# A change to a kernel

A Trainium2 kernel in raw Bass. Each change is traced through the code before it is run; then its result is given, and at the end why.

## The inputs

From the reference program:

~~~python
D_MODEL = 1024
BATCH = 1
SEQ = 512
DEPTH = 2
RMS_EPS = 1e-6
ROPE_THETA = 500000.0
HEAD_DIM = 64
ROPE_DIMS = HEAD_DIM // 4
Q_BLOCK = 128
NEG_INF = -1e30
MLSTM_HEADS = 4
MLSTM_HEAD_DIM = D_MODEL // 2 // MLSTM_HEADS
MLSTM_W = MLSTM_HEADS * MLSTM_HEAD_DIM
MLSTM_CHUNK = 64
CONV_WIDTH = 4
DIFF_HEADS = 4
DIFF_HEAD_DIM = D_MODEL // 2 // DIFF_HEADS // 2
DIFF_W = DIFF_HEADS * 2 * DIFF_HEAD_DIM
NSA_HEADS = D_MODEL // HEAD_DIM
NSA_KV_HEADS = 4
NSA_HEAD_DIM = HEAD_DIM
NSA_Q_W = NSA_HEADS * NSA_HEAD_DIM
NSA_KV_W = NSA_KV_HEADS * NSA_HEAD_DIM
CMP_BLOCK = 32
CMP_STRIDE = 16
CMP_HIDDEN = 256
SEL_BLOCK = 64
N_SEL = 6
N_LOCAL = 2
WINDOW = 256
NSA_Q_BLOCK = 32
FORCE_SCORE = 1e4
FFN_HIDDEN = -(-8 * D_MODEL // (3 * 256)) * 256
EVEN_SPLITS = (2 * MLSTM_W, MLSTM_W, MLSTM_W, MLSTM_HEADS, MLSTM_HEADS, DIFF_W, DIFF_W, DIFF_W)
ODD_SPLITS = (NSA_Q_W,) + (NSA_KV_W,) * 6 + (3 * NSA_HEADS,)
kernel_name = "hybrid_mlstm_diffattn_nsa_swiglu"
~~~

The reference program's inputs, by name, type and shape:

~~~text
x: float32 [1, 512, 1024]
l0_mix_norm: float32 [1024]
l0_w_in: float32 [1024, 3592]
l0_conv_w: float32 [4, 1024]
l0_b_igate: float32 [4]
l0_b_fgate: float32 [4]
l0_mlstm_norm: float32 [4, 128]
l0_lam_q1: float32 [64]
l0_lam_k1: float32 [64]
l0_lam_q2: float32 [64]
l0_lam_k2: float32 [64]
l0_diff_norm: float32 [4, 128]
l0_w_out: float32 [1024, 1024]
l0_ffn_norm: float32 [1024]
l0_w_gate: float32 [1024, 2816]
l0_w_up: float32 [1024, 2816]
l0_w_down: float32 [2816, 1024]
l1_mix_norm: float32 [1024]
l1_w_in: float32 [1024, 2608]
l1_cmp_pos_k: float32 [32, 64]
l1_cmp_w1_k: float32 [2048, 256]
l1_cmp_w2_k: float32 [256, 64]
l1_cmp_pos_v: float32 [32, 64]
l1_cmp_w1_v: float32 [2048, 256]
l1_cmp_w2_v: float32 [256, 64]
l1_b_gate: float32 [16, 3]
l1_w_out: float32 [1024, 1024]
l1_ffn_norm: float32 [1024]
l1_w_gate: float32 [1024, 2816]
l1_w_up: float32 [1024, 2816]
l1_w_down: float32 [2816, 1024]
final_norm: float32 [1024]
~~~

## The kernel

This version passes the check below. Parts that the changes do not touch are left out, as marked.

~~~python
from contextlib import ExitStack
import concourse.bass as bass
from concourse import mybir
ALU = mybir.AluOpType
ACT = mybir.ActivationFunctionType
AX = mybir.AxisListType
F32 = mybir.dt.float32
F32R = mybir.dt.float32r
P = 128
D = 1024
T = 512
KT = D // P
TT = T // P
# ... lines 14 to 20 left out
NCMP, CPAD = 31, 32
# ... lines 22 to 33 left out
def shape_constants():
# ... lines 35 to 51 left out
    n = np.arange(CPAD)
    for i in range(TT):
        seen = (n[None, :] < NCMP) & (16 * n[None, :] + 31 <= i * P + r[:, None])
        c[:, K_CADD + i * CPAD:K_CADD + (i + 1) * CPAD] = np.where(seen, 0.0, -BIG)
        if i == 0:
            c[:, K_VIS:K_VIS + CPAD] = seen
# ... lines 58 to 134 left out
NSETS = TT * 2 * HEADS
# ... lines 136 to 149 left out
BATCHES = NSETS // 8
def batch_tiles(b):
    return set_tiles(*set_of(8 * b)[0:2])
ROUNDS = []
for _b in range(BATCHES):
    _step = 4 if batch_tiles(_b) >= 3 else 8
    ROUNDS += [range(_n, _n + _step) for _n in range(8 * _b, 8 * _b + 8, _step)]
LAST_ROUND = [max(k for k, sets in enumerate(ROUNDS) if sets[0] // 8 == b) for b in range(BATCHES)]
def round_of(n):
    return next(k for k, sets in enumerate(ROUNDS) if n in sets)
def sets_in(k):
    return ROUNDS[k] if 0 <= k < len(ROUNDS) else range(0)
def score_bank(n):
    sets = ROUNDS[round_of(n)]
    r = n - sets[0]
    return r if len(sets) == 4 else r // 4 * 2 + r % 2
def score_column(n):
    sets = ROUNDS[round_of(n)]
    return 256 * ((n - sets[0]) // 2 % 2) if len(sets) == 8 else 0
def scores_seen(n):
    sets = ROUNDS[round_of(n)]
    return n + 1 if len(sets) == 4 else n // 4 * 4 + 4
def maxima_before(n):
    k = round_of(n)
    before = ROUNDS[k - 1]
    return before[0] + len(before) // 2 * (1 + score_bank(n) // 2)
def probs_column(n):
    return 256 * (n // 8 % 2) if batch_tiles(n // 8) <= 2 else 0
VALUE_STEPS = []
for _b in range(BATCHES):
    _w = batch_tiles(_b)
    _first = 2 if _w >= 3 and _b < 7 else _w
    VALUE_STEPS += [(LAST_ROUND[_b] + 2 + (s >= _first), _b, s) for s in range(_w)]
def values_in(k):
    return [(b, s) for at, b, s in VALUE_STEPS if at == k]
def values_end(b):
    return max(at for at, c, _ in VALUE_STEPS if c == b)
def ended_in(k):
    return [b for b in range(BATCHES) if values_end(b) == k]
END_ROUND = values_end(BATCHES - 1) + 1
TAKES = []
for _b in range(BATCHES):
    _count = {1: 4, 2: 2}.get(batch_tiles(_b), 1)
    TAKES += [(_n, _count) for _n in range(8 * _b, 8 * _b + 8, _count)]
TAKE_OF = {first + k: t for t, (first, count) in enumerate(TAKES) for k in range(count)}
# ... lines 195 to 201 stand in the diff
for _k in range(END_ROUND + 1):
    TURNS += [("probs", t) for t in takes_in(_k - 1)] + [("sums", b) for b in ended_in(_k - 1)]
TURN_AT = {turn: p for p, turn in enumerate(TURNS)}
def turn_column(n):
    first, _ = TAKES[TAKE_OF[n]]
    return (n - first) * batch_tiles(n // 8) * P
def gain_at(n, m, it=0):
    c = GAIN[n] + m
    return slice(c, c + 1) if isinstance(it, int) else bass.ds(it * 2 + c, 1)
def tile_at(m, it=0, step=2):
    return slice(m * T, (m + 1) * T) if isinstance(it, int) else bass.ds(it * (step * T) + m * T, T)
def trunk(nc, A, consts, out):
    with ExitStack() as ctx:
        at = [(nc.sbuf_base + 31) // 32 * 32]
        def place(name, width, dt=F32, offset=None):
            o = at[0] if offset is None else offset
            if offset is None:
                at[0] += (4 * width + 31) // 32 * 32
            return nc.alloc_sbuf_tensor_at(name, [P, width], dt, offset=o)[:, :]
        sems = {}
        def S(name):
            if name not in sems:
                sems[name] = ctx.enter_context(nc.semaphore(name))
            return sems[name]
        kc = place("shape_constants", K_END)
        par = place("feature_params", PROWS)
        hT = place("residual", KT * T)
        y_at = at[0]
        yh = place("y_high", KT * T, F32R)
        yl = place("y_low", KT * T, F32R)
        rinv = place("rinv", T)
        raw = [place(f"raw{s}", UNIT) for s in range(RAW)]
        wh = [place(f"w_high{s}", UNIT, F32R) for s in range(SPL)]
        wl = [place(f"w_low{s}", UNIT, F32R) for s in range(SPL)]
        tmp = [place(f"work{s}", 516) for s in range(4)]
        rcol = place("rcol", 4)
        msq = place("msq", 4)
        ssx = place("ssx", 4)
        bif = place("bias_if", 2)
        bgate = place("bias_gate", 48)
        lams = place("lam_sums", 2)
        lame = place("lam_exps", 2)
        neglam = place("neg_lambda", 4)
        w2k = place("w2k", 256)
        w2v = place("w2v", 128)
        ucol = place("u_col", 16)
        densq = place("den_sq", 4)
        em2col = place("exp_neg2m_col", 16)
        hss = place("head_sumsq", 32)
        hrc = place("head_rms", 32)
# ... lines 252 to 258 stand in the diff
        arena = (at[0] + 127) // 128 * 128
        assert arena + 4 * 2 * HT * T <= nc.sbuf_usable_end, (arena + 4 * 2 * HT * T, nc.sbuf_usable_end)
        def row(name, first, rows, dt=F32):
            return place(name, rows * T, dt, arena + 4 * first * T)
        qk = row("qk_m", 0, 8)
        vm = place("v_m", 4 * VMW, F32, arena + 4 * 8 * T)
        so = row("sig_o", 13, 4)
        qd = row("q_d", 17, 4)
        kd = row("k_d", 21, 4)
        vd = row("v_d", 25, 4)
        sn = [row(f"step{s}", 29 + s, 1) for s in range(8)]
        decay = [row("decay0", 13, 3), row("decay1", 29, 3), row("decay2", 25, 4)]
        nmb = row("neg_m_rows", 37, 4)
        pT = [row(f"diff_probs_T{s}", 41 + s, 1) for s in range(2)]
        osb = [place(f"head_rows{s}", P, F32, arena + 4 * (43 * T + s * P)) for s in range(2)]
        osq = place("head_squares", P, F32, arena + 4 * (43 * T + 2 * P))
        mixh = [row("mix_high_m", 4, 4, F32R), row("mix_high_d", 21, 4, F32R)]
        mixl = [row("mix_low_m", 0, 4, F32R), row("mix_low_d", 17, 4, F32R)]
        xnat = row("x_rows", 29, 8)
        grow = row("gate_rows", 29, 8)
        prow = row("param_rows", 37, 1)
        lamv = row("lam_vectors", 38, 1)
        xsq = row("x_squares", 39, 2)
        ipre, fpre = row("i_pre", 41, 1)[0:4, :], row("f_pre", 42, 1)[0:4, :]
        gsum, godd = row("gate_sums", 43, 1)[0:64, :], row("gate_odd", 40, 1)[0:64, :]
        Gh = row("ffn_high", 0, HT, F32R)
        Gl = row("ffn_low", HT, HT, F32R)
        qraw = row("q_raw", 0, 8)
        gpre = row("gate_pre", 31, 1)[0:48, :]
        selm = row("sel_mask", 0, 4)
        tk = row("topk_work", 4, 2)
        qrot = row("q_rot", 8, 8)
        ksd = row("k_sel_dup", 16, 4)
        kwd = row("k_win_dup", 20, 4)
        vsw = row("v_sel_win", 24, 4)
        oacc = row("o_rows", 28, 8)
        kvd = [row("k_cmp_dup", 28, 4), row("v_cmp_dup", 32, 4)]
        kph = row("cmp_in_high", 36, 4, F32R)
        kpl = row("cmp_in_low", 40, 4, F32R)
        sr = [row(f"score{s}", r, 1) for s, r in enumerate((6, 41, 7, 40, 36, 37, 38, 39))]
        eT = [place(f"probs_T{s}", 8 * T, F32, y_at + 4 * 8 * T * s) for s in range(2)]
# ... lines 300 to 306 stand in the diff
        orow = place("out_rows", KT * T, F32, y_at + 4 * KT * T)
        abank = [ctx.enter_context(nc.psum_tensor(f"acc{b}", [P, T], F32)) for b in range(ABANKS)]
        aux = ctx.enter_context(nc.psum_tensor("aux", [P, 4, T], F32))
        ident = kc[:, K_IDENT:K_IDENT + P]
        ones = kc[:, K_ONES:K_ONES + P]
        ropec, ropes = kc[:, K_ROPEC:K_ROPEC + T], kc[:, K_ROPES:K_ROPES + T]
        FIN = [[abank[2], abank[3]], [aux[:, 2, :], aux[:, 3, :]], [abank[1], aux[:, 1, :]], [abank[2], abank[3]]]
        SCORE = [aux[:, 0, :], aux[:, 1, :], abank[2][:, :], abank[3][:, :]]
        TURN = [aux[:, 2, :], aux[:, 3, :], abank[1][:, :]]
        TR = abank[2][:, 0:P]
        OUT = [abank[3][:, :], aux[:, 2, :]]
        def num(k):
            return (qk if k < 4 else qd)[:, (k % 4) * T:(k % 4 + 1) * T]
        def step(n):
            return (n // 16, n % 16 // 4, n % 4)
        def decay_of(h, i):
            if h == 3:
                return sn[3] if i == 3 else decay[2][:, block_at(4) + block_at(i):block_at(4) + block_at(i + 1)]
            return decay[h][:, block_at(i):block_at(i + 1)]
        def v_dst(name, i):
            if name == "VD":
                return vd[:, tcol(i)].rearrange("p (h n) -> p h n", n=P)
            return vm[:, i * VMW:(i + 1) * VMW].rearrange("p (h n) -> p h n", n=P + 1)[:, :, 0:P]
        def rows(name):
            return A[name].rearrange("(k p) n -> p k n", p=P)
        w_in0, w_in1 = rows("l0_w_in"), rows("l1_w_in")
        w_out = [rows("l0_w_out"), rows("l1_w_out")]
        w_gate = [rows("l0_w_gate"), rows("l1_w_gate")]
        w_up = [rows("l0_w_up"), rows("l1_w_up")]
        w_down = [rows("l0_w_down"), rows("l1_w_down")]
        w1 = {"C1K": rows("l1_cmp_w1_k"), "C1V": rows("l1_cmp_w1_v")}
        def ps(tile):
            b = BANK[tile][0]
            return abank[b] if b < ABANKS else aux[:, b - ABANKS, :]
        def col(m, n=P):
            return slice(m * n, (m + 1) * n)
        def tcol(m):
            return slice(m * T, (m + 1) * T)
        def bank_free(tile):
# ... lines 346 to 403 left out
        def scores_at(n):
            c, w = score_column(n), batch_tiles(n // 8) * P
            return SCORE[score_bank(n)][:, c:c + w]
        def probs_at(n):
            c, w = probs_column(n), batch_tiles(n // 8) * P
            return sr[n % 8][:, c:c + w]
        def take_probs(eng, t):
            n, count = TAKES[t]
# ... lines 412 to 426 left out
        def _(sp):
# ... lines 428 to 469 left out
            for i in range(1, TT):
# ... lines 471 to 480 left out
            for i in range(TT):
# ... lines 482 to 484 left out
            sp.wait_ge(S("out_done"), 16 * TT)
        @block.tensor
        def _(pe):
# ... lines 488 to 508 left out
            def token_unit(u, tiles, j, fresh=False, behind=None):
                s = u % SPL
                unit_split(u)
                for i, tile in enumerate(tiles):
# ... lines 513 to 521 left out
                    if i == TT - 1:
# ... lines 523 to 525 left out
                    if behind:
                        behind(i)
            def gate_spread(i):
                if i == 0:
                    pe.wait_ge(S("gate_rows"), 7)
                    pe.wait_ge(S("consts_in"), 16)
                    for t in range(TT):
# ... lines 533 to 560 left out
            def norm_columns(n):
                pe.wait_ge(S("sq_sum"), 9 * n)
                for i in range(TT):
# ... lines 564 to 580 left out
            def first_tokens(i):
                tile = ("VD", i)
                wait_bank(pe, tile)
                for k in range(2):
# ... lines 585 to 588 left out
                    if i < TT - 1:
# ... lines 590 to 594 left out
                if i == TT - 1:
# ... lines 596 to 619 left out
            for j in range(4):
                token_unit(AT["VM", j], [("VM", i) for i in range(4)], j, behind=gate_spread if j == 3 else None)
# ... lines 622 to 656 left out
            def values(n):
                m, h, i = step(n)
                if n == 0:
                    for k in range(TT):
                        wait_taken(pe, ("VD", k))
                if n == 16:
                    for k in range(TT):
# ... lines 664 to 767 left out
            def last_tile(u0):
# ... lines 769 to 798 left out
                for i in range(TT):
# ... lines 800 to 866 left out
            def cmp_scores(i):
# ... lines 868 to 872 left out
                for h in range(HEADS):
                    a = slice(64 * (h % 2), 64 * (h % 2) + 64)
                    q = slice((h // 2) * T + i * P, (h // 2) * T + (i + 1) * P)
                    mm = pe.matmul(aux[:, h % 2, (h // 2) * CPAD:(h // 2 + 1) * CPAD], qraw[a, q],
                                   kcd[a, (h // 4) * CPAD:(h // 4 + 1) * CPAD], start=True, stop=True)
# ... lines 878 to 887 left out
            def cmp_sum(i):
                pe.wait_ge(S("c_probsT"), i + 1)
                if i == 0:
                    pe.wait_ge(S("vcb"), 1)
                for g in range(GROUPS):
                    tile = ("OC", 2 * i + g // 2)
                    if g % 2 == 0:
                        wait_bank(pe, tile)
                    mm = pe.matmul(ps(tile)[:, col(g % 2, 256)], cT[i][:, col(g)], vcb[:, col(g, 256)],
                                   start=True, stop=True)
                    if g % 2:
                        mm.then_inc(S("c_sum"), 1)
            def set_scores(n):
# ... lines 901 to 908 left out
                else:
                    pe.wait_ge(S("c_masked"), TT)
# ... lines 911 to 916 left out
            for j in range(4):
                token_unit(FIRST["VSW"] + j, [("VSW", i) for i in range(4)], j)
                if j == 0:
                    hidden_turn("C1V")
                    wait_taken(pe, ("GT", 0))
                    for i in range(TT):
# ... lines 923 to 939 left out
            def wait_turn_bank(turn):
                p = TURN_AT[turn]
                if p < 2:
                    pe.wait_ge(S("c_probsT"), TT)
                elif p == 2:
                    wait_taken(pe, ("OC", 7))
                else:
# ... lines 947 to 949 left out
                    else:
                        pe.wait_ge(S("sums_taken"), k + 1)
            def take_turn(t):
                first, count = TAKES[t]
                wait_turn_bank(("probs", t))
                for n in range(first, first + count):
                    pe.wait_ge(S("s_exp"), n + 1)
                    c, probs = turn_column(n), probs_at(n)
                    for s in range(batch_tiles(n // 8)):
                        mm = pe.transpose(turn_bank(("probs", t))[:, c + s * P:c + (s + 1) * P], probs[:, col(s)], ident)
                    mm.then_inc(S("s_turned"), 1)
            def set_values(b, s):
                i, win, h = set_of(8 * b)
                keys, tiles = set_keys(i, win), set_tiles(i, win)
                if s == 0:
                    for t in range(TAKE_OF[8 * b + 7] - 1, TAKE_OF[8 * b + 7] + 1):
                        wait_probs(pe, t)
                    wait_bank(pe, ("OB", b))
                probs = eT[b % 2].rearrange("p (h t) -> p h t", t=T)
                for g in range(2):
                    v = (keys.start // P + s) * T + 256 * win + (h // 4 + g) * HD
                    mm = pe.matmul(ps(("OB", b))[64 * g:64 * g + 64, :].rearrange("p (h q) -> p h q", q=P),
                                   vsw[:, v:v + HD], probs[:, 4 * g:4 * g + 4, col(s)],
                                   start=(s == 0), stop=(s == tiles - 1))
                if s == tiles - 1:
                    mm.then_inc(S("s_sum"), 1)
            def sums_turn(b):
                wait_taken(pe, ("OB", b))
                wait_turn_bank(("sums", b))
                for a in range(4):
                    mm = pe.transpose(turn_bank(("sums", b))[:, col(a)], osum[b % 2][:, col(a)], ident)
                mm.then_inc(S("sums_turned"), 1)
            def rows_turn(q):
                i, half = TT - 1 - q // 2, q % 2
                pe.wait_ge(S("o_added"), 8 if i >= 2 else 12 if i == 1 else 15 + half)
                if q < 4:
                    pe.wait_ge(S("s_max"), NSETS)
                else:
                    pe.wait_ge(S("mix_low"), MIXED + q - 3)
                for m in range(4):
                    f = i * D + (4 * half + m) * P
                    mm = pe.transpose(SCORE[q % 4][:, col(m)], oacc[:, f:f + P], ident)
                mm.then_inc(S("rows_turned"), 1)
            cmp_sum(0)
# ... lines 994 to 1005 stand in the diff
                    sums_turn(b)
                if k == len(ROUNDS):
                    for q in range(4):
                        rows_turn(q)
                if k == END_ROUND - 1:
                    for q in range(4, 6):
                        rows_turn(q)
                for b, s in values_in(k):
                    set_values(b, s)
            u = FIRST["WO1"]
            unit_split(u)
            wait_bank(pe, ("WO1", 0))
            for first, end in ((P, T), (0, P)):
                pe.wait_ge(S("mix_low"), MIXED + (6 if first else 8))
                for k in range(KT):
                    f = slice(k * T + first, k * T + end)
                    mm = mm3(ps(("WO1", 0))[:, first:end], wh[u % SPL][:, col(k)], wl[u % SPL][:, col(k)],
                             oh[:, f], ol[:, f], k == 0, k == KT - 1)
                    if first and k == 1:
                        sums_turn(BATCHES - 1)
                    if first and k == 2:
                        rows_turn(6)
                    if first and k == 6:
                        rows_turn(7)
            mm.then_inc(S("unit_done"), 1)
            for m in range(1, 8):
                feature_unit(u + m, ("WO1", m), source=(oh, ol))
            ffn(1)
        @block.scalar
        def _(act):
            def norm_y(n, m, it=0):
                act.activation(yh[:, tile_at(m, it)], hT[:, tile_at(m, it)], ACT.Copy,
                               scale=par[:, gain_at(n, m, it)]).then_inc(S("y_high"), 1)
            def square(n, m, it=0):
                if 9 * (n - 1) + m:
                    act.wait_ge(S("sq_sum"), 9 * (n - 1) + m + it * 2)
                act.activation(tmp[1 + m % 2][:, 0:T], hT[:, tile_at(m, it)], ACT.Square).then_inc(S("sq"), 1)
            def norm_rows(n):
# ... lines 1044 to 1064 left out
            def first_y(i):
                wait_taken(act, ("X", 2 * i))
                for m in range(2):
                    f = slice(m * T + i * P, m * T + (i + 1) * P)
                    act.activation(yh[:, f], hT[:, f], ACT.Copy, scale=par[:, gain_at(0, m)])\
                       .then_inc(S("y_tile_high" if i < TT - 1 else "y_high"), 1)
# ... lines 1071 to 1088 left out
            for i in range(TT):
# ... lines 1090 to 1096 left out
            def post(u):
# ... lines 1098 to 1131 left out
                elif name in ("Q", "KS", "KW", "VC"):
                    if (name, j) == ("Q", 3):
                        act.wait_ge(S("hidden_turned"), 1)
                        act.activation(hid.rearrange("p (k g n) -> p k g n", k=2, n=CPAD)[:, :, :, 0:NCMP],
# ... lines 1136 to 1152 left out
                elif name == "VSW":
                    if j == 0:
                        act.wait_ge(S("hidden_turned"), 2)
                        act.wait_ge(S("v_hidden_zero"), 2)
                        for hc in range(2):
                            turned = aux[:, 3, hc * P:hc * P + CCOLS].rearrange("p (g n) -> p g n", n=NCMP)
                            act.activation(vhid[hc].rearrange("p (g h n) -> p g h n", h=4, n=CPAD)[:, :, :, 0:NCMP],
                                           turned.unsqueeze(2).to_broadcast([P, GROUPS, 4, NCMP]), ACT.Copy)\
# ... lines 1161 to 1184 left out
            def cmp_take(i):
                act.wait_ge(S("c_turned"), i + 1)
                act.activation(cT[i], aux[:, 2, :], ACT.Copy).then_inc(S("c_probsT"), 1)
# ... lines 1188 to 1239 left out
            def exponentials(n):
                m, h, i = step(n)
                w = (i + 1) * P
                for j in range(2):
                    s, c = 2 * (n % 4) + j, 2 * (n % 8) + j
                    act.wait_ge(S("d_max"), 2 * n + j + 1)
                    act.activation(sn[s][:, 0:w], sn[s][:, 0:w], ACT.Exp, scale=-1.0, bias=nmx[:, c:c + 1],
                                   accum_out=rsum[:, c:c + 1]).then_inc(S("d_exp"), 1)
# ... lines 1248 to 1311 left out
                    act.activation(so[:, tcol(j)], so[:, tcol(j)], ACT.Sigmoid).then_inc(S("sig_o"), 1)
                if s in (6, 8, 10, 12):
                    h = (s - 6) // 2
                    act.wait_ge(S("o_num"), 4 * h + 4)
                    head_high(4 + h)
                if s >= 17:
                    act.wait_ge(S("head_gated"), s - 16)
                    head_high(s - 17)
                if s >= 2:
                    work(2 * s - 3)
            act.wait_ge(S("o_num"), 31)
            head_high(3, slice(0, 3 * P))
            act.wait_ge(S("o_num"), 32)
            head_high(3, slice(3 * P, T))
            for u in range(FIRST["WO0"], FIRST["UP0"]):
                if u < FIRST["UP0"] - 1:
                    split_high(act, u + SPL)
                post(u)
            ffn(0)
            for u in range(FIRST["KC"], FIRST["WO1"]):
                if u < FIRST["WO1"] - 1:
                    split_high(act, u + SPL)
                post(u)
            def rows_high(q):
                i, half = TT - 1 - q // 2, q % 2
                act.wait_ge(S("rows_turned"), q + 1)
                act.activation(oh.rearrange("p (m t) -> p m t", t=T)[:, 4 * half:4 * half + 4, col(i)],
                               SCORE[q % 4].rearrange("p (m t) -> p m t", t=P), ACT.Copy)\
                   .then_inc(S("mix_high"), 1)
            def take_sums(b):
                if b >= 2:
                    act.wait_ge(S("sums_turned"), b - 1)
                act.wait_ge(S("s_sum"), b + 1)
                act.activation(osum[b % 2], ps(("OB", b))[:, :], ACT.Copy).then_inc(bank_free(("OB", b)), 1)
            def set_exp(n):
                b = n // 8
                act.wait_ge(S("s_max"), n + 1)
                if b >= 2 and n % 8 == 0:
                    act.wait_ge(S("s_coef"), b - 1)
# ... lines 1351 to 1362 stand in the diff
                        take_probs(act, taken.pop(0))
                for t in taken:
                    take_probs(act, t)
                for q in range(4) if k == len(ROUNDS) else range(4, 6) if k == END_ROUND - 1 else ():
                    rows_high(q)
            for q in range(6, 8):
                rows_high(q)
            for u in range(FIRST["WO1"], FIRST["UP1"]):
                if u < FIRST["UP1"] - 1:
                    split_high(act, u + SPL)
                post(u)
            ffn(1)
            for h in range(2):
                tokens = slice(7 * T + 256 * h, 7 * T + 256 * h + 256)
                act.wait_ge(S("half_added"), h + 1)
                if h == 0:
                    act.wait_ge(S("sq_sum"), 27 + 7)
                act.activation(tmp[2][:, 256 * h:256 * h + 256], hT[:, tokens], ACT.Square)\
                   .then_inc(S("half_square"), 1)
                act.activation(hg[:, tokens], hT[:, tokens], ACT.Copy, scale=par[:, gain_at(4, 7)])\
                   .then_inc(S("half_gained"), 1)
                act.wait_ge(S("out_scale"), h + 1)
                for i in (2 * h, 2 * h + 1):
                    act.wait_ge(S("fin_high"), i + 1)
                    act.activation(orow[:, i * D + T:i * D + 2 * T], FIN[i][1][:, :], ACT.Copy,
                                   scale=rcol[:, i:i + 1]).then_inc(S("out_high"), 1)
        @block.vector
        def _(dve):
            def norm_low(n, m, it=0, step=1):
                dve.wait_ge(S("y_high"), 8 * n + m + 1 + it * 2)
                dve.scalar_tensor_tensor(out=yl[:, tile_at(m, it, 2)], in0=hT[:, tile_at(m, it, 2)],
                                         scalar=par[:, gain_at(n, m, it)],
                                         in1=yh[:, tile_at(m, it, 2)].bitcast(F32),
                                         op0=ALU.mult, op1=ALU.subtract).then_inc(S("y_low"), 1)
            def mean_square(n):
                if n == 0:
                    dve.wait_ge(S("x_sq"), TT)
                    src = ssx
                else:
# ... lines 1402 to 1404 left out
            def norm_diag(n):
                dve.wait_ge(S("rcol"), n + 1)
                dve.tensor_tensor(tmp[3][:, 0:T].rearrange("p (i t) -> p i t", t=P),
                                  ident.unsqueeze(1).to_broadcast([P, TT, P]),
                                  rcol.unsqueeze(2).to_broadcast([P, TT, P]), ALU.mult).then_inc(S("norm_diag"), 1)
# ... lines 1410 to 1416 left out
            def first_low(i, m):
                if i < TT - 1:
# ... lines 1419 to 1422 left out
                dve.scalar_tensor_tensor(out=yl[:, f], in0=hT[:, f], scalar=par[:, gain_at(0, m)],
                                         in1=yh[:, f].bitcast(F32), op0=ALU.mult, op1=ALU.subtract)\
                   .then_inc(S("y_tile_low" if i < TT - 1 else "y_low"), 1)
# ... lines 1426 to 1440 left out
            for i in range(1, TT):
# ... lines 1442 to 1498 left out
            def post(u):
# ... lines 1500 to 1523 left out
                elif name == "VSW":
                    if j == 0:
                        dve.wait_ge(S("gates_turned"), 1)
                        dve.tensor_tensor(gates.rearrange("p (i n) -> p i n", n=48),
                                          aux[:, 2, 0:192].rearrange("p (i n) -> p i n", n=48),
                                          bgate.unsqueeze(1).to_broadcast([P, TT, 48]), ALU.add)\
# ... lines 1530 to 1584 left out
                    dve.wait_ge(S("rope_done"), 57)
                    cmp_shift(0)
                elif name == "C1V" and j == 3:
                    wait_unit(dve, u)
                    dve.memset(vcb, 0.0).then_inc(S("vc_zero"), 1)
                    dve.wait_ge(S("rope_done"), 60)
                    cmp_shift(1)
                    cmp_probs(0)
                elif name in ("WO0", "WO1"):
                    wait_unit(dve, u)
                    dve.tensor_tensor(hT[:, tcol(j)], ps((name, j))[:, :], hT[:, tcol(j)], ALU.add)\
                       .then_inc(bank_free((name, j)), 1)
                    norm_low(1 + 2 * int(name[2]), j)
                    if j == 7:
                        split_low(dve, u + SPL)
            def token_take(u, dst):
                name, _ = stage_of(u)
                dve.wait_ge(S("rows_done"), 2)
                for i in (1, 3):
                    if i == 3:
                        wait_unit(dve, u)
                    dve.tensor_scalar(dst[:, tcol(i)], ps((name, i))[:, :], rcol[:, i:i + 1], None, ALU.mult)\
                       .then_inc(bank_free((name, i)), 1)
            def cmp_shift(i):
                x3 = tmp[i % 2][:, 0:T].rearrange("p (h n) -> p h n", n=CPAD)
                dve.wait_ge(S("c_scores"), i + 1)
                if i >= 2:
                    dve.wait_ge(S("c_turned"), i - 1)
                dve.tensor_tensor(tmp[i % 2][:, 0:T].rearrange("p (k a n) -> p a k n", a=2, n=CPAD),
                                  aux[:, 0:2, 0:256].rearrange("p a (k n) -> p a k n", n=CPAD),
                                  kc[:, K_CADD + i * CPAD:K_CADD + (i + 1) * CPAD].unsqueeze(1).unsqueeze(1)
                                  .to_broadcast([P, 2, 8, CPAD]), ALU.add).then_inc(S("c_masked"), 1)
                dve.wait_ge(S("c_masked"), i + 1)
                dve.tensor_reduce(nmx, x3, AX.X, ALU.max).then_inc(S("c_max"), 1)
                dve.wait_ge(S("c_max"), i + 1)
                dve.tensor_tensor(x3, x3, nmx.unsqueeze(2).to_broadcast([P, 16, CPAD]), ALU.subtract)\
                   .then_inc(S("c_shifted"), 1)
            def cmp_probs(i):
                x3 = tmp[i % 2][:, 0:T].rearrange("p (h n) -> p h n", n=CPAD)
# ... lines 1624 to 1636 stand in the diff
                k = slice(c * CCOLS, (c + 1) * CCOLS)
                dve.wait_ge(S("cmp_high"), e + 1)
                dve.scalar_tensor_tensor(out=kpl[:, k].rearrange("p (g n) -> p g n", n=NCMP), in0=cmp_view(v, c),
                                         scalar=par[:, C_POSK + e:C_POSK + e + 1],
                                         in1=kph[:, k].bitcast(F32).rearrange("p (g n) -> p g n", n=NCMP),
                                         op0=ALU.add, op1=ALU.subtract).then_inc(S("cmp_low"), 1)
            def gate_rows():
                g = [grow[0:4, tcol(k)] for k in range(8)]
                s = S("gate_rows")
                dve.memset(g[7], 1.0).then_inc(s, 1)
                dve.wait_ge(S("f_soft"), 3)
                dve.scalar_tensor_tensor(out=g[1], in0=fpre, scalar=0.0, in1=g[0],
                                         op0=ALU.min, op1=ALU.subtract).then_inc(s, 1)
                dve.wait_ge(s, 2)
                dve.tensor_tensor_scan(g[2], g[7], g[1], 0.0, ALU.mult, ALU.add).then_inc(s, 1)
                dve.wait_ge(s, 3)
                dve.wait_ge(S("i_pre"), 1)
                dve.scalar_tensor_tensor(out=g[3], in0=ipre, scalar=bif[0:4, 0:1], in1=g[2],
                                         op0=ALU.add, op1=ALU.subtract).then_inc(s, 1)
                dve.wait_ge(s, 4)
                dve.tensor_tensor_scan(g[4], g[3], g[3], 0.0, ALU.max, ALU.max).then_inc(s, 1)
                dve.wait_ge(s, 5)
                dve.scalar_tensor_tensor(out=g[5], in0=g[2], scalar=-1.0, in1=g[4],
                                         op0=ALU.mult, op1=ALU.subtract).then_inc(s, 1)
                dve.tensor_scalar(g[6], g[4], -1.0, None, ALU.mult).then_inc(s, 1)
            def ffn_post(layer, t, c, it=0):
                n = HT * layer + t
                tile = (f"UP{layer}", 2 * t + c)
                wait_unit(dve, FIRST[f"UP{layer}"] + 2 * t + c, it, 4)
                if c == 0:
                    if t >= 2:
                        dve.wait_ge(S("ffn_prod"), n - 1 + it * 2)
                    take(tmp[2 * (t % 2)][:, 0:T], tile).then_inc(bank_free(tile), 1)
                    if t >= 1:
                        ffn_low(layer, t - 1, it)
                else:
                    take(tmp[2 * (t % 2) + 1][:, 0:T], tile).then_inc(bank_free(tile), 1)
            def ffn_low(layer, t, it=0):
                dve.wait_ge(S("ffn_high"), HT * layer + t + 1 + it * 2)
# ... lines 1676 to 1714 left out
            def head_mean(n):
                m, h, i = step(n)
                dve.wait_ge(S("o_sq"), n + 1)
                if m == 0:
                    r0 = rsum[:, 2 * (n % 8):2 * (n % 8) + 1]
# ... lines 1720 to 1739 left out
            def diff_mix(n):
# ... lines 1741 to 1744 left out
                dve.reciprocal(coef[:, c:c + 1], rsum[:, c + 1:c + 2]).then_inc(s, 1)
                dve.wait_ge(s, 2 * n + 1)
                dve.tensor_scalar(coef[:, c + 1:c + 2], coef[:, c:c + 1], rsum[:, c:c + 1], neglam[:, 0:1],
                                  ALU.mult, ALU.mult).then_inc(s, 1)
                dve.wait_ge(s, 2 * n + 2)
                dve.scalar_tensor_tensor(out=a, in0=b, scalar=coef[:, c + 1:c + 2], in1=a,
# ... lines 1751 to 1853 left out
            def select_step(k):
# ... lines 1855 to 1860 left out
                other = s3.unsqueeze(2).to_broadcast([P, 4, 8, 8])
                own = s3.unsqueeze(3).to_broadcast([P, 4, 8, 8])
                if k:
                    dve.wait_ge(s, k)
                if k == 0:
                    dve.tensor_reduce(ph.rearrange("p (g n) -> p g n", n=CPAD),
                                      tmp[1][:, 0:T].rearrange("p (g h n) -> p g n h", h=4, n=CPAD), AX.X, ALU.add)\
# ... lines 1868 to 1876 left out
                elif k == 4:
                    dve.tensor_tensor(s3, imp.rearrange("p (g j) -> p g j", j=8),
                                      kc[:, K_SA:K_SA + 8].unsqueeze(1).to_broadcast([P, 4, 8]), ALU.mult)\
                       .then_inc(s, 1)
                elif k == 5:
                    dve.tensor_tensor(s3, s3, kc[:, K_SB:K_SB + 8].unsqueeze(1).to_broadcast([P, 4, 8]), ALU.add)\
                       .then_inc(s, 1)
                elif k == 6:
                    dve.tensor_tensor(gt.rearrange("p (g j k) -> p g j k", j=8, k=8), other, own, ALU.is_gt)\
                       .then_inc(s, 1)
                elif k == 7:
                    dve.tensor_tensor(eq.rearrange("p (g j k) -> p g j k", j=8, k=8), other, own, ALU.is_equal)\
                       .then_inc(s, 1)
                elif k == 8:
                    dve.tensor_tensor(eq.rearrange("p (g m) -> p g m", m=64), eq.rearrange("p (g m) -> p g m", m=64),
                                      kc[:, K_KLT:K_KLT + 64].unsqueeze(1).to_broadcast([P, 4, 64]), ALU.mult)\
                       .then_inc(s, 1)
                elif k == 9:
                    dve.tensor_tensor(gt, gt, eq, ALU.add).then_inc(s, 1)
                elif k == 10:
                    dve.tensor_reduce(rank, gt.rearrange("p (b k) -> p b k", k=8), AX.X, ALU.add).then_inc(s, 1)
                else:
                    dve.tensor_scalar(selb, rank, NSEL - 0.5, -BIG, ALU.is_ge, ALU.mult).then_inc(s, 1)
            def cmp_out(i):
                dve.wait_ge(S("gates"), 1)
                for half in range(2):
                    tile = ("OC", 2 * i + half)
                    dve.wait_ge(S("c_sum"), 2 * i + half + 1)
                    g = gate_of(i, half, 0)
                    dve.tensor_tensor(oacc[:, i * D + half * T:i * D + (half + 1) * T].rearrange("p (h d) -> p h d", d=HD),
                                      ps(tile)[:, :].rearrange("p (h d) -> p h d", d=HD),
                                      g.unsqueeze(2).to_broadcast([P, 8, HD]), ALU.mult).then_inc(bank_free(tile), 1)
            def set_max(n):
                i, win, h = set_of(n)
                w = set_tiles(i, win) * P
                if n >= 8:
                    dve.wait_ge(S("s_turned"), n - 7 if probs_column(n) == 0 and n < 80 else n - 15)
                dve.wait_ge(S("s_scores"), scores_seen(n))
                if win:
                    mask = kc[:, K_WIN + 3 * P - w:K_WIN + 3 * P]
                elif i < TT - 1:
                    mask = kc[:, K_CAUSAL + T - w:K_CAUSAL + T]
                else:
                    mask = selm[:, tcol(h // 4)]
                    if h % 4 == 0:
                        dve.wait_ge(S("topk"), 16)
                dve.tensor_tensor_reduce(probs_at(n), scores_at(n), mask, -(HD ** -0.5), BIG,
# ... lines 1924 to 1939 stand in the diff
                    dve.wait_ge(S("o_added"), b - 1)
                dve.tensor_tensor(tmp[b % 2][:, 0:T].rearrange("p (g a d) -> p a g d", g=2, d=HD),
                                  turn_bank(("sums", b)).rearrange("p (a g d) -> p a g d", g=2, d=HD),
                                  coef[:, c:c + 8].rearrange("p (g a) -> p a g", a=4).unsqueeze(3)
                                  .to_broadcast([P, 4, 2, HD]), ALU.mult)\
                   .then_inc(S("sums_taken"), 1)
            def rows_low(q):
                i, half = TT - 1 - q // 2, q % 2
                dve.wait_ge(S("mix_high"), MIXED + q + 1)
                dve.tensor_tensor(ol.rearrange("p (m t) -> p m t", t=T)[:, 4 * half:4 * half + 4, col(i)],
                                  SCORE[q % 4].rearrange("p (m t) -> p m t", t=P),
# ... lines 1951 to 1963 stand in the diff
                        cmp_out(2 * k + r // 2)
                    if r in behind and taken:
# ... lines 1966 to 1971 stand in the diff
                for b in ended_in(k - 1):
                    batch_out(b)
                for q in range(4) if k == len(ROUNDS) else range(4, 6) if k == END_ROUND - 1 else ():
                    rows_low(q)
            for q in range(6, 8):
                rows_low(q)
            for u in range(FIRST["WO1"], FIRST["UP1"]):
                if u < FIRST["UP1"] - 1:
                    split_low(dve, u + SPL)
                post(u)
            ffn(1)
            for h in range(2):
                tokens = slice(256 * h, 256 * h + 256)
                dve.wait_ge(S("half_done"), h + 1)
                dve.tensor_tensor(hT[:, 7 * T + 256 * h:7 * T + 256 * h + 256], ps(("DN1", 7 - h))[:, tokens],
                                  hT[:, 7 * T + 256 * h:7 * T + 256 * h + 256], ALU.add).then_inc(S("half_added"), 1)
                dve.wait_ge(S("half_cols"), h + 1)
                dve.tensor_scalar(msq[:, 2 * h:2 * h + 2],
                                  aux[:, 0, 4 * h:4 * h + 4].rearrange("p (i w) -> p i w", w=2)[:, :, 0],
                                  1.0 / D, EPS, ALU.mult, ALU.add).then_inc(S("msq"), 1)
                dve.wait_ge(S("out_scale"), h + 1)
                for i in (2 * h, 2 * h + 1):
                    dve.wait_ge(S("fin_low"), i + 1)
                    dve.tensor_scalar(orow[:, i * D:i * D + T], FIN[i][0][:, :], rcol[:, i:i + 1], None, ALU.mult)\
                       .then_inc(S("out_low"), 1)
        @block.gpsimd
        def _(pool):
            pool.memset(neghalf, -0.5).then_inc(S("half_ready"), 1)
            pool.wait_ge(S("half_ready"), 1)
            pool.memset(vm.rearrange("p (s n) -> p s n", n=P + 1)[:, :, P:P + 1], 1.0).then_inc(S("ones_in"), 1)
            pool.wait_ge(S("raw_in1"), 16)
            pool.dma_start(bif[0:4, 0:1], A["l0_b_igate"].unsqueeze(1)).then_inc(S("small_in"), 16)
            pool.dma_start(bif[32:36, 1:2], A["l0_b_fgate"].unsqueeze(1)).then_inc(S("small_in"), 16)
            pool.dma_start(bgate, A["l1_b_gate"].rearrange("h b -> (h b)").partition_broadcast(P))\
               .then_inc(S("small_in"), 16)
            for n, name in enumerate(("l0_lam_q1", "l0_lam_k1", "l0_lam_q2", "l0_lam_k2")):
                pool.dma_start(lamv[:, 64 * n:64 * n + 64], A[name].partition_broadcast(P)).then_inc(S("small_in"), 16)
            for hc in range(2):
# ... lines 2010 to 2070 left out
            def decay_cut(h):
# ... lines 2072 to 2074 left out
                for i in range(TT):
# ... lines 2076 to 2105 left out
            def select_masks():
                pool.wait_ge(S("topk"), 12)
                selb = tk[:, 224:256]
                for g in range(4):
                    pool.tensor_tensor(selm[:, tcol(g)].rearrange("p (j t) -> p j t", j=8),
                                       kc[:, K_CAUSAL:K_CAUSAL + T].rearrange("p (j t) -> p j t", j=8),
                                       selb[:, 8 * g:8 * g + 8].unsqueeze(2).to_broadcast([P, 8, 64]), ALU.add)\
                        .then_inc(S("topk"), 1)
            for b in range(NSETS // 8):
# ... lines 2115 to 2117 left out
                pool.wait_ge(S("sums_taken"), b + 1)
# ... lines 2119 to 2152 left out
~~~

## The check

Each version is built for the chip and then run in the instruction-level simulator with its race detector on. The run must end, and the outputs must be finite and agree with the reference within bounds. A version can fail by a data race, a semaphore race, a deadlock, NaN or inf, wrong values, a read of memory that it has not written, or a refusal by the build. The simulator fills memory that was never written with NaN and refuses most reads of bytes that still belong to an earlier tile.

## Change 1, to the kernel above

~~~diff
--- before.py
+++ after.py
@@ -195,7 +195,16 @@
 def takes_in(k):
     return [t for t, (first, _) in enumerate(TAKES) if first in sets_in(k)]
 def on_act(t):
-    return batch_tiles(TAKES[t][0] // 8) >= 2 and t % 2 == 0
+    return t % 2 == (batch_tiles(TAKES[t][0] // 8) == 1)
+def places_of_takes(k, act):
+    sets = sets_in(k)
+    if not sets or k == 1:
+        return ()
+    if len(sets) == 4:
+        return (0, 1) if act else (1, 3)
+    if batch_tiles(sets[0] // 8) == 1:
+        return (5,) if act else (3,)
+    return (3, 6) if act else (7,)
 def taken_before(t):
     return sum(on_act(k) == on_act(t) for k in range(t + 1))
 TURNS = []
@@ -252,7 +261,7 @@
         gates = place("gates", 192)
         nmx = place("neg_max", 16)
         rsum = place("row_sum", 16)
-        coef = place("coef", 16)
+        coef = place("coef", 24)
         kcd = place("kc_dup", 128)
         hid = place("cmp_hidden", 256)
         neghalf = place("neg_half", 32)
@@ -300,7 +309,8 @@
         osum = [row(f"branch_sums{s}", 42 + s, 1) for s in range(2)]
         vcb = row("vc_blocks", 42, 2)
         vhid = [row(f"v_hidden{s}", 28 + s, 1) for s in range(2)]
-        cT = [row(f"cmp_probs_T{i}", 36 + i, 1) for i in range(TT)]
+        cT = [row(f"cmp_probs_T{i}", 36 + i, 1) for i in range(TT - 1)]
+        cT.append(place(f"cmp_probs_T{TT - 1}", T, F32, y_at + 4 * 8 * T))
         hrow = row("hidden_rows", 30, 1)
         hg = place("h_gained", KT * T, F32, y_at)
         oh, ol = row("o_high", 8, 8, F32R), row("o_low", 16, 8, F32R)
@@ -994,12 +1004,11 @@
             set_scores(2)
             set_scores(3)
             cmp_sum(1)
-            cmp_sum(2)
             for k in range(1, END_ROUND):
                 for n in sets_in(k):
-                    if n == 6:
-                        cmp_sum(3)
                     set_scores(n)
+                    if n in (5, 7):
+                        cmp_sum(n // 2)
                 for t in takes_in(k - 1):
                     take_turn(t)
                 for b in ended_in(k - 1):
@@ -1351,12 +1360,12 @@
                 act.activation(probs_at(n), probs_at(n), ACT.Exp, scale=-1.0, bias=nmx[:, n % 16:n % 16 + 1],
                                accum_out=rsum[:, n % 16:n % 16 + 1]).then_inc(S("s_exp"), 1)
             for k in range(END_ROUND + 1):
-                if k == 17:
+                if k == 12:
                     split_high(act, FIRST["WO1"] + 1)
                 for b in ended_in(k - 1):
                     take_sums(b)
                 sets, taken = sets_in(k), [t for t in takes_in(k - 1) if on_act(t)]
-                behind = (0, 1) if len(sets) == 4 else (1, 3)
+                behind = places_of_takes(k, True)
                 for r, n in enumerate(sets):
                     set_exp(n)
                     if r in behind and taken:
@@ -1624,13 +1633,13 @@
                 dve.wait_ge(S("c_exp"), i + 1)
                 dve.tensor_reduce(rsum, x3, AX.X, ALU.add).then_inc(S("c_rsum"), 1)
                 dve.wait_ge(S("c_rsum"), i + 1)
-                dve.reciprocal(coef, rsum).then_inc(S("c_coef"), 1)
+                dve.reciprocal(coef[:, 0:16], rsum).then_inc(S("c_coef"), 1)
                 if i == 0:
                     dve.tensor_tensor(x3, x3, kc[:, K_VIS:K_VIS + CPAD].unsqueeze(1).to_broadcast([P, 16, CPAD]),
                                       ALU.mult).then_inc(S("c_cut"), 1)
                     dve.wait_ge(S("c_cut"), 1)
                 dve.wait_ge(S("c_coef"), i + 1)
-                dve.tensor_tensor(x3, x3, coef.unsqueeze(2).to_broadcast([P, 16, CPAD]), ALU.mult)\
+                dve.tensor_tensor(x3, x3, coef[:, 0:16].unsqueeze(2).to_broadcast([P, 16, CPAD]), ALU.mult)\
                    .then_inc(S("c_probs"), 1)
             def cmp_low(e):
                 v, c = e // CHUNKS, e % CHUNKS
@@ -1924,16 +1933,16 @@
                                          ALU.add, ALU.min, nmx[:, n % 16:n % 16 + 1]).then_inc(S("s_max"), 1)
             def batch_coef(b):
                 i, win, h = set_of(8 * b)
-                c = 8 * (b % 2)
+                c, r = 8 * (b % 3), 8 * (b % 2)
                 dve.wait_ge(S("s_exp"), 8 * b + 8)
-                if b >= 2:
-                    dve.wait_ge(S("sums_taken"), b - 1)
-                dve.reciprocal(coef[:, c:c + 8], rsum[:, c:c + 8]).then_inc(S("s_recip"), 1)
+                if b >= 3:
+                    dve.wait_ge(S("sums_taken"), b - 2)
+                dve.reciprocal(coef[:, c:c + 8], rsum[:, r:r + 8]).then_inc(S("s_recip"), 1)
                 dve.wait_ge(S("s_recip"), b + 1)
                 dve.tensor_tensor(coef[:, c:c + 8], coef[:, c:c + 8], gate_of(i, h // 8, 1 + win), ALU.mult)\
                    .then_inc(S("s_coef"), 1)
             def batch_out(b):
-                c = 8 * (b % 2)
+                c = 8 * (b % 3)
                 dve.wait_ge(S("sums_turned"), b + 1)
                 dve.wait_ge(S("s_coef"), b + 1)
                 if b >= 2:
@@ -1951,13 +1960,10 @@
                                   oh.bitcast(F32).rearrange("p (m t) -> p m t", t=T)[:, 4 * half:4 * half + 4, col(i)],
                                   ALU.subtract).then_inc(S("mix_low"), 1)
             for k in range(END_ROUND + 1):
-                if k == 17:
+                if k == 13:
                     split_low(dve, FIRST["WO1"] + 1)
-                for b in range(BATCHES):
-                    if LAST_ROUND[b] + 2 == k:
-                        batch_coef(b)
                 sets, taken = sets_in(k), [t for t in takes_in(k - 1) if not on_act(t)]
-                behind = (2, 3) if len(sets) == 4 else (4, 7)
+                behind = places_of_takes(k, False)
                 for r, n in enumerate(sets):
                     set_max(n)
                     if k < 2 and r % 2:
@@ -1966,6 +1972,9 @@
                         take_probs(dve, taken.pop(0))
                 for t in taken:
                     take_probs(dve, t)
+                for b in range(BATCHES):
+                    if LAST_ROUND[b] + 1 == k:
+                        batch_coef(b)
                 if 3 <= k < 9:
                     select_step(2 * k - 6)
                     select_step(2 * k - 5)
~~~

### Trace

1. The hunks in order:
   - `on_act` and the new `places_of_takes` set which engine copies a turned bank to `eT`, and after which set.
   - `coef` grows from 16 to 24 columns.
   - `cT[3]` moves from row 39 to `y_at + 4*8*T`.
   - PE issues `cmp_sum(2)` after `set_scores(5)` and `cmp_sum(3)` after `set_scores(7)`.
   - The scalar engine runs `split_high` at round 12, with new take places.
   - `cmp_probs` slices `coef[:, 0:16]`.
   - `batch_coef` and `batch_out` use slot `b % 3`, with the wait `sums_taken >= b-2`.
   - The vector engine runs `split_low` at 13 and `batch_coef` at `LAST_ROUND[b] + 1`, after the takes.

2. Tables. `NSETS` is 128 and `BATCHES` 16. The waits in `rows_turn` and the 256 window fit tile counts of 3 or 4 for batches 0-7, 2 for 8-11 and 1 for 12-15. Rounds 0-15 hold four sets, rounds 16-23 eight. `LAST_ROUND` is 2b+1 for b<8, then b+8. `values_end` is 2b+4 for b<7, 17 for b=7, then b+10. `END_ROUND` is 26. Takes 0-63 hold one set, 64-79 two, 80-87 four.

3. `on_act`. With two or more tiles, even takes go to the scalar engine as before. With one tile, `t % 2 == True` sends 81, 83, 85 and 87 there, and 80, 82, 84 and 86 to the vector engine. Does PE still wait for every take? `set_values` waits on the last two takes of the batch. These are now one per engine, and `taken_before` counts through `on_act`, so earlier takes are covered if `wait_probs` uses that count; its lines are left out.

4. Can the scalar engine's new one-tile takes overwrite an `eT` slot still being read? Lines 412-426 of `take_probs` are left out. Take 81 needs the turns of sets 100-103, made in PE round 21. Batch 10, the earlier user of `eT[0]`, has its value matmuls in PE round 20. The Trainium skill says matmuls complete in program order, so a wait on the turn also covers those reads. The two engines read different `TURN` banks, since neighbouring turns rotate over three.

5. `cT[3]` at `y_at + 4*8*T` covers yl feature tile 0, and also head 0 of `eT[1]`. Is yl tile 0 still needed? `token_unit(u, tiles, j)` runs four units for the whole contraction; its inner reads are left out, but eight feature tiles over four units put tile 0 in unit 0. The vector engine's `post` for VSW 0 waits on `gates_turned`, and PE handles the gates after unit 0 (`wait_taken(pe, ("GT", 0))`). The placement of `cmp_probs(3)` and of its transposes is left out. By the double buffering of `cmp_shift` they come after that post, and `cmp_take(3)` waits for `c_turned >= 4`. Nothing printed lets the write run ahead of unit 0.

6. The other side of the alias: `eT[1]` is first written by take 8, whose turn PE issues at k=3. `cmp_sum(3)` reads `cT[3]` at k=1. PE completes in order, so the take's dependence on set 8 being turned covers the read. Names stay unique: three rows named 0 to 2, then `cmp_probs_T3`.

7. The rows left behind: `sr[4..7]` are rows 36-39, and `cT[0..2]` are 36-38. `set_max(6)` overwrites row 38 after `s_scores >= 7`. PE reaches that increment after `cmp_sum(2)`, which follows `set_scores(5)`. `set_max(7)` writes row 39, no longer a `cT`. `set_max(4)` and `set_max(5)` come behind `cmp_sum(0)` and `cmp_sum(1)`. Closed. `vcb` shares rows with `osum`, first written by `take_sums(0)` at k=5, long after.

8. Can k=1 lock? Vector order: `set_max` 4, 5, `cmp_out(2)`, 6, 7, `cmp_out(3)`, then takes 1 and 3, because `places_of_takes(1, ...)` is empty. PE order: scores 4, 5, sum 2, scores 6, 7, sum 3, turns 0-3. `maxima_before` is 2, 2, 4, 4, all met in round 0. The sums need earlier OC tiles, drained by `cmp_out(1)` and `cmp_out(2)`. Turn 2 needs OC 7, drained by `cmp_out(3)`, which precedes any take in the vector order. Turn 3 needs take 0, which the scalar engine makes after `set_exp(7)`. No cycle.

9. A middle round, k=8: vector takes follow r=1 and r=3, scalar takes r=0 and r=1. Turn 31 reuses the bank of turn 28, taken by the scalar engine after `set_exp(32)`. `set_max(35)` needs `s_turned >= 28`, met in PE round 7. It closes.

10. k=16 is the tight one. Sets 64-71 wait for `s_turned >= n-7`, so `set_max(71)` needs 64, the turn of set 63 in this same round. The vector engine makes no take before place 7. The bank sequence is 58, 59, S5, 60, 61, 62, 63:
    - Turns 60, 61 and 62 need 58, 59 and S5, all taken in round 15.
    - Turn 63 needs take 60, which the scalar engine makes after `set_exp(67)`.
    - `set_max(67)` needs only `s_turned >= 60`, met in round 15.
    
    So take 60 happens, turn 63 happens, and `set_max(71)` proceeds. Take 62 sits behind `set_exp(70)`, whose maximum needs 63 turns. No lock.

11. k=17: sets 72-79 need at most 64 turns. S6 needs take 65, made at vector place 7 from turn 65, already issued. k=18: sets 80-87 need at most 72, turned in round 17. k=20: vector place 3 takes 77; turn 79 needs take 76 behind `set_exp(101)`, whose `set_max` follows place 3 but does not need turn 79. k=21: takes 80 and 81 go one per engine. k=24 has no sets, so `()` leaves the takes to the final loop.

12. `coef` slots. Batch b waits for `sums_taken >= b-2`, so `batch_out(b-3)` must be earlier in the same queue. Rounds, coef against out: b=3, 8 against 5; b=8, 17 against 15; b=9, 18 against 17; b=10, 19 against 18; b=15, 24 against 23. Always earlier, and that read finishes before the overwrite. `coef[:, 16:24]` is first read by `batch_out(2)`, after `s_coef >= 3`.

13. `rsum` keeps two slots through `r = 8 * (b % 2)`. `set_exp(8b)` waits for `s_coef >= b-1`. For b=10 that is round 18 against the coefficient of batch 8 in round 17; for b=9, 17 against 16. The read waits for `s_exp >= 8b+8`, complete by round `LAST_ROUND[b]`. Reciprocal and multiply keep their `s_recip` wait.

14. `cmp_probs` slices 16 columns, so the broadcast to `[P, 16, CPAD]` keeps its shape; `diff_mix` slices as well. `coef` adds 32 bytes. The space total cannot be formed, as `RAW`, `SPL` and `K_END` are left out, so the assert remains a small risk.

15. `split_high` at 12 precedes `split_low` at 13. The `u + SPL` loops imply two split slots, so unit WO1+1 reuses the slot of VSW 3, which PE finished before the rounds. `wh` and `wl` do not overlay the arena. The bodies are left out, but neither move crosses another printed split.

16. No printed line yields a fault. The riskiest new access is `cT[3]` over `eT[1]` and `y_low`. It is closed by PE order between `cmp_sum(3)` in round 1 and the turn of set 8 in round 3, and by `c_turned >= 4` on the early side. The nearest deadlock, at round 16, closes through take 60. The forecast is a pass, with residual risk in the unseen `token_unit` reads and the space assert.

Verdict before the run: it passes the check (chance of passing: 88 in 100).

### Result

The version passed the check.

## Why change 1 passed

A near version read memory that it had not written, or went out of bounds:

~~~text
RuntimeError: Attempt to read data for sbuf tensor cmp_probs_T3_158 (id: 115) accessed memory that's potentially conflicting with
  - score7_147 (line 229, 
~~~

From that version to this one:

~~~diff
--- before.py
+++ after.py
@@ -310,5 +310,6 @@
         vcb = row("vc_blocks", 42, 2)
         vhid = [row(f"v_hidden{s}", 28 + s, 1) for s in range(2)]
-        cT = [row(f"cmp_probs_T{i}", 36 + i, 1) for i in range(TT)]
+        cT = [row(f"cmp_probs_T{i}", 36 + i, 1) for i in range(TT - 1)]
+        cT.append(place(f"cmp_probs_T{TT - 1}", T, F32, y_at + 4 * 8 * T))
         hrow = row("hidden_rows", 30, 1)
         hg = place("h_gained", KT * T, F32, y_at)
~~~

Moving `cmp_sum(3)` behind `set_scores(7)` was the easiest place to break. The list `(6, 41, 7, 40, 36, 37, 38, 39)` puts `sr[7]`, named `score7`, in row 39, and `36 + i` would put `cT[3]` there too.

`set_max(7)` waits for `s_scores` to reach `scores_seen(7)` = 8, which `set_scores(7)` supplies. That count no longer covers `cmp_sum(3)`, issued after it, so the vector engine may write `score7` before PE has read `cmp_probs_T3`. The near version had exactly that placement, and its message names both tensors. In the old kernel `if n == 6: cmp_sum(3)` came ahead of `set_scores(6)`, so the count of 8 covered the read.

`cT.append(place(f"cmp_probs_T{TT - 1}", T, F32, y_at + 4 * 8 * T))` removes the overlap. `cT[2]`, in row 38 with `sr[6]`, may stay: `cmp_sum(2)` follows `set_scores(5)`, and `set_max(6)` needs a count of 7.

The new home overlays `eT[1]`, first filled from the turn of set 8, which PE issues at `k` = 3, after `cmp_sum(3)` at `k` = 1.

The deciding rule, that a wait covers only PE work issued no later than the increment, rests on the code and on the Trainium skill's statement that matmuls complete in program order.

On a chip. No chip run of this version is shown, and a pass in the simulator leaves that open.

The trace in hindsight. The forecast was right. Step 7 decided it: it set `sr[4..7]` on rows 36-39, tied `set_max(6)` to a count of 7, and noted that row 39 is "no longer a `cT`". It did not spell out that a count of 8 would miss `cmp_sum(3)`; the near version's message shows this. Step 6 closed the `eT[1]` side.

One detail in step 12 is wrong: `batch_coef(2)` itself reads `coef[:, 16:24]` first, in its gate multiply, after its own reciprocal has written it and `s_recip` has reached 3. The step's conclusion stands. 

Step 2 inferred the tile counts. Steps 3 and 4 lean on left-out lines of `wait_probs` and `take_probs`. Step 5 guessed the `token_unit` reads and where `cmp_probs(3)` stands, step 8 the banks of the OC tiles, step 15 the split slots. The pass settles these for the simulator, along with step 14's space assert.

To carry over. When a PE read is moved later past a semaphore increment, check every buffer that shares its bytes: the overwriting engine must be ordered after the read, as by a wait that counts an increment on the read itself or on a later matmul or transpose, or the buffer must move to bytes whose next writer is ordered after it.
